# A change to a kernel

A Trainium2 kernel in raw Bass. Each change is traced through the code before it is run; then its result is given, and at the end why.

## The inputs

From the reference program:

~~~python
D_MODEL = 1024
BATCH = 1
SEQ = 2048
DEPTH = 2
N_MIXERS = 2
N_ATTN_LAYERS = (DEPTH + 1) // 2
N_REC_LAYERS = DEPTH // 2
HEAD_DIM = 64
N_HEADS = D_MODEL // HEAD_DIM
N_KV_HEADS = 2
GROUP = N_HEADS // N_KV_HEADS
ATTN_WIDTH = N_HEADS * HEAD_DIM
KV_WIDTH = N_KV_HEADS * HEAD_DIM
ATTN_IN = 2 * ATTN_WIDTH + 2 * KV_WIDTH
WINDOW = 128
ATTN_BLOCK = 128
ROPE_THETA = 500000.0
ROPE_DIM = HEAD_DIM // 4
REC_HEADS = 8
REC_KEY_DIM = 128
REC_VALUE_DIM = D_MODEL // REC_HEADS
FORGET_DIM = REC_HEADS * REC_KEY_DIM
REC_WIDTH = REC_HEADS * REC_VALUE_DIM
REC_IN = 2 * FORGET_DIM + 2 * REC_WIDTH
REC_CHUNK = 32
NORM_EPS = 1e-6
DEPTH_2 = 1
D_MIX = D_MODEL
GLA_HEADS = 4
GLA_DK = 64
GLA_DV = 128
GLA_KW = GLA_HEADS * GLA_DK
GLA_VW = GLA_HEADS * GLA_DV
GLA_GATE_RANK = 16
GLA_TAU = 16.0
GLA_CHUNK = 64
RWKV_HEAD = 64
RWKV_W = D_MIX - GLA_VW
RWKV_HEADS = RWKV_W // RWKV_HEAD
RWKV_DECAY_RANK = 64
RWKV_A_RANK = 64
RWKV_GN_EPS = 64e-5
GLA_IN = sum(GLA_SPLITS)
def setup_inputs(seed=0):
    out = dict(first_inputs(seed))
    for name, value in second_inputs(seed + 1).items():
        if name != "x":
            out[name + "_2"] = value
    return out
def setup_inputs(seed=0):
    import zlib
    import numpy as np
    out = dict(_drawn_inputs(seed))
    spreads = {}
    factors = {'attn_sinks': 5.612,
     'rec_gnorm_w': 3.957,
     'gla_gate_bias_2': 4.971,
     'gla_norm_w_2': 4.459,
     'rwkv_w_up_2': 4.257,
     'rwkv_a0_2': 6.77,
     'rwkv_k_k_2': 4.081,
     'rwkv_k_a_2': 3.382,
     'rwkv_ln_w_2': 4.76,
     'rwkv_ln_b_2': 22.312}
    for name, (base, spread) in spreads.items():
        noise = np.random.default_rng([zlib.crc32(name.encode()), seed]).standard_normal(out[name].shape)
        drawn = base * np.exp(spread * noise) if base else spread * noise
        out[name] = __import__('jax').numpy.asarray(drawn.astype(out[name].dtype))
    for name, factor in factors.items():
        out[name] = (out[name] * factor).astype(out[name].dtype)
    return out
~~~

## The kernel

This version passes the check below. Parts that the changes do not touch are left out, as marked.

~~~python
import itertools
from contextlib import ExitStack
import numpy as np
import concourse.bass as bass
from concourse import mybir
F32 = mybir.dt.float32
F32R = mybir.dt.float32r
I32 = mybir.dt.int32
I8 = mybir.dt.int8
ACT = mybir.ActivationFunctionType
ALU = mybir.AluOpType
AX = mybir.AxisListType
P = 128
T = 2048
D = 1024
NT = T // P
KC = D // P
G = 512
NG = T // G
# ... lines 20 to 22 left out
NKV = 2
# ... lines 24 to 57 left out
def constant_tables():
# ... lines 59 to 61 left out
    col = np.arange(G)[None, :] + 0 * s
# ... lines 63 to 79 left out
    cols, spans, at, off = [], {}, {}, 0
    for phase, parts in phases.items():
        start, at[phase] = off, {}
# ... lines 83 to 103 left out
    def did(self, name):
        assert self.names[(self.n - self.base) % len(self.names)] == name, (name, self.names)
        self.n += 1
        return self.sem, self.each
    def by(self, name, unit=0):
        assert unit >= 0, (name, unit)
        return self.sem, self.each * (self.base + unit * len(self.names) + self.names.index(name) + 1)
# ... lines 111 to 119 left out
        before = self.order[i - len(self.aps)] if i >= len(self.aps) else None
        return self.place[what], before
    def at(self, *what):
        return self.place[what]
# ... lines 124 to 141 left out
def act(e, out, a, f, bias=0.0, scale=1.0, accum=None):
    if accum is None:
        return e.activation(out, a, f, bias=bias, scale=scale)
    return e.activation(out, a, f, bias=bias, scale=scale, accum_out=accum)
# ... lines 146 to 149 left out
class Core:
    def __init__(self, nc, ctx, ins, spans, at):
        self.nc, self.ctx, self.ins, self.table = nc, ctx, ins, None
        self.pe, self.act, self.dve, self.pool, self.sp = nc.tensor, nc.scalar, nc.vector, nc.gpsimd, nc.sync
        self.every, self.stores, self.known = [], [], {}
        self.before, self.freed, self.ready = [], [], []
        self.bank = [ctx.enter_context(nc.psum_tensor(f"bank{i}", [P, 512], F32))[:, :] for i in range(8)]
        sb = lambda n, w, dt=F32: ctx.enter_context(nc.sbuf_tensor(n, [P, w], dt))
        whole = lambda n: sb(n, KC * T)[:, :].rearrange("p (c t) -> p c t", c=KC)
        at_byte = nc.sbuf_base
        self.hT, self.hT_cut = whole("hT"), self.second_name("hT_cut", KC * T, at_byte, KC)
        at_byte = nc.sbuf_base
        self.oT, self.oT_cut = whole("oT"), self.second_name("oT_cut", KC * T, at_byte, KC)
        self.spans, self.at = spans, at
# ... lines 164 to 169 left out
        self.arena = sb("arena", self.arena_words)
# ... lines 171 to 181 left out
    def cols(self, name):
        o, w = COLUMNS[name]
        return self.columns[:, o:o + w]
    def room(self, words):
        a = self.arena[:, self.used:self.used + words]
        self.used += words
        assert self.used <= self.arena_words, self.used
        return a
    def room_cut(self, words):
        at = self.used
# ... lines 192 to 202 left out
    def loads(self, name):
        return self.steps(name, "in", each=16)
    def phase(self):
        self.before = [s.end() for s in self.every if s.n]
# ... lines 207 to 213 left out
    def ln(self, out, a, bias=0.0, scale=1.0):
# ... lines 215 to 218 left out
    def tanh(self, out, a, bias=0.0, scale=1.0):
        self.table = "tanh"
        return act(self.act, out, a, ACT.Tanh, bias, scale)
# ... lines 222 to 228 left out
def norm_steps(k):
    s = {"act": k.steps("norm_squares", "sq"), "dve": k.steps("norm_scale", "mean", "scaled"),
         "pool": k.steps("norm_root", "root"), "pe": k.steps("norm_turned", "t0", "t1"),
         "hT": k.steps("hT_written", "h0", "h1")}
# ... lines 233 to 235 left out
    b, before = banks.take(f"h{half}", tile)
# ... lines 237 to 242 left out
def keep_rows(k, S, banks, nw, tile, half):
    v = k.dve
    v.wait_ge(*S["pe"].by(f"t{half}", tile))
    v.tensor_tensor(k.hT[:, 4 * half:4 * half + 4, tile * P:(tile + 1) * P],
                    banks.at(f"h{half}", tile).rearrange("p (c t) -> p c t", c=4),
                    bc(nw[:, 4 * half:4 * half + 4], 2, P), ALU.mult).then_inc(*S["hT"].did(f"h{half}"))
def attention(k):
    k.phase()
    pe, a, v, pool, sp = k.pe, k.act, k.dve, k.pool, k.sp
    w_in = k.ins["attn_w_in"][0]
    x_in = k.ins["x"][0]
# ... lines 254 to 258 left out
    U = 4 * NT
    cols = lambda g: slice(g * G, (g + 1) * G)
    rows_1 = k.room(KC * G).rearrange("p (c n) -> p c n", c=KC)
    w_at = [k.room_cut(2 * 2 * WB) for _ in range(WN)]
    raw = [x[0].rearrange("p (s c n) -> p s c n", s=2, c=2)[:, 0] for x in w_at]
    w_lo, w_hi = ([x[1].rearrange("p (s c n) -> p s c n", s=2, c=2)[:, s] for x in w_at] for s in range(2))
    q_rows = [k.hT[:, :, cols(3)], rows_1, k.oT[:, :, cols(3)], k.hT[:, :, cols(0)]]
# ... lines 266 to 278 stand in the diff
    csv, snv = (x.rearrange("p (n f) -> p n f", f=RH) for x in (cs, sn))
    k_pair = [k.room(NKV * 2 * P).rearrange("p (g s t) -> p g s t", g=NKV, s=2) for _ in range(2)]
    kd, ab = k.room(2 * P), k.room(2 * 18 * ROPE)
    qT = k.room(8 * P)
    prob, probT = k.rooms(2, QUAD * 2 * P), k.rooms(2, QUAD * 2 * P)
    stat = k.rooms(3, 6 * QUAD)
# ... lines 285 to 291 stand in the diff
    h_a, h_v = k.steps("h_rounded", "hi"), k.steps("h_rest", "lo")
    f_pe = k.steps("fill_products", "p")
    r_v = k.steps("qkv_rows", "a", "b")
    z_a, z_v = k.steps("z_tanh", "th"), k.steps("z_gated", "u", "o")
    l_v = k.steps("z_late", "m")
    set_v = k.steps("attention_columns", "nw", "zb", "hb")
# ... lines 298 to 309 left out
    def taken(kind, n):
        at = {"h0": (N["hT"], "h0"), "h1": (N["hT"], "h1"), "q0": (Qa, "q0"), "q1": (Qa, "q1"), "k": (Qa, "k"),
              "s0": (s_v, "m0"), "s1": (s_v, "m1"), "t0": (t0_a, "t"), "t1": (t1_a, "t"), "o": (o_v, "o"),
# ... lines 313 to 333 left out
    ahead = {8: [("na", 4)], 11: [("na", 5), ("nb", 4)], 14: [("nb", 5)], 17: [("na", 6)], 20: [("na", 7), ("nb", 6)],
             23: [("nb", 7)], 26: [("angles",)], 50: [("rope", 0)], 54: [("prep", 0)]}
    for c in range(KC):
        ahead[32 + 2 * c] = [("cut", 1, c)]
    beside = {}
    for g in (2, 3):
        for i in range(4):
            beside.setdefault(16 * (g - 2) + 2 + 2 * i, []).append(("na", 4 * g + i))
            beside.setdefault(16 * (g - 2) + 3 + 2 * i, []).append(("nb", 4 * g + i))
        for c in range(KC):
            beside.setdefault(16 * (g - 2) + 11 + c // 2, []).append(("cut", g, c))
    def in_turn(**does):
        def do(name, *args):
# ... lines 347 to 354 stand in the diff
            next(fill)
            for event in ahead.get(n, ()):
                do(*event)
        went = 64
        for u in range(-2, U + 1):
            step = (u + 2) % 4
            left = due(u) - went
# ... lines 362 to 375 stand in the diff
                do("rope", (u + 2) // 4 + 1)
            if step == 3 and (u + 2) // 4 + 1 < NT:
                do("prep", (u + 2) // 4 + 1)
            for _ in range(left - 3):
                next(fill)
            for event in beside.get(u, ()):
                do(*event)
            if u == U - 1:
# ... lines 384 to 392 stand in the diff
                sp.wait_ge(*f_pe.by("p", n - WN))
# ... lines 394 to 408 stand in the diff
            load_w(n)
            for t in tiles_behind.get(n, ()):
                load_x(t)
    def on_pe():
        def nb(t):
            pe.wait_ge(*N["dve"].by("scaled", t))
            for half in range(2):
# ... lines 416 to 418 left out
                for j in range(4):
                    ins = pe.transpose(b[:, j * P:(j + 1) * P], h_at(t)[:, half, j * P:(j + 1) * P], k.c("ident"))
                ins.then_inc(*N["pe"].did(f"t{half}"))
        def fill():
            for m in range(NG * blocks):
                g, b = block_of(m)
                pair = []
                for name in names_of(m):
                    bank, before = fb.take(*name)
                    if before is not None:
                        pe.wait_ge(*taken(*before))
                    pair.append(bank)
                for c in range(KC):
                    n = 4 * m + c // 2
                    hi, lo = h_hi[g][:, c, :], k.hT_cut[:, c, cols(g)]
                    wh, wl = w_hi[n % WN][:, c % 2, :], w_lo[n % WN][:, c % 2, :]
                    if b == 0:
                        pe.wait_ge(*h_v.by("lo", KC * g + c))
                    if c % 2 == 0:
                        pe.wait_ge(*w_p.by("lo", n))
                    if b < of_rows:
                        for i in range(4):
                            t0 = slice(i * P, (i + 1) * P)
                            ins = product(pe, pair[i // 2][:, i % 2 * WB:(i % 2 + 1) * WB], (hi[:, t0], lo[:, t0]), (wh, wl),
                                          start=(c == 0 and i % 2 == 0), stop=(c == KC - 1 and i % 2 == 1))
                    else:
                        for i in range(2):
                            f0 = slice(i * P, (i + 1) * P)
                            ins = product(pe, pair[i], (wh[:, f0], wl[:, f0]), (hi, lo), start=(c == 0), stop=(c == KC - 1))
                    if c % 2:
                        ins.then_inc(*f_pe.did("p"))
                    yield
        def prep(t):
# ... lines 452 to 468 left out
        def scores(u):
# ... lines 470 to 485 left out
        def turn(u):
# ... lines 487 to 506 left out
                                    pair[:, s, par, :, :], start=(s == first), stop=(s == 1))
            ins.then_inc(*o_pe.did("o"))
        in_turn(nb=nb, fill=fill, prep=prep, scores=scores, turn=turn, values=values)
    def on_act():
        def rounded(n):
            if n < NG * PAIRS:
# ... lines 513 to 520 stand in the diff
            if c == 0:
                a.wait_ge(*N["hT"].by("h1", 4 * g + 3))
                if g >= 2:
                    a.wait_ge(*ended(blocks * (g - 1) - 1))
            act(a, h_hi[g][:, c, :], k.hT[:, c, cols(g)], ACT.Copy).then_inc(*h_a.did("hi"))
        def tanh(m, i):
            g, b = block_of(m)
            if b < of_rows:
                return
            f = 2 * (b - of_rows) + i
            n = g * KC + f
            if n == 0:
                a.wait_ge(*set_v.by("hb"))
            a.wait_ge(*ended(m))
# ... lines 535 to 543 stand in the diff
                if n >= 8 and n % 8 < 2:
                    tanh(n // 8 - 1, n % 8)
                yield
            for i in range(2):
                tanh(NG * blocks - 1, i)
        def angles():
            for i, out in enumerate((sn, cs)):
                a.wait_ge(*rope_v.by(f"r4{i}"))
                act(a, out, k.oT[:, 7, 3 * NT * RH:4 * NT * RH], ACT.Sin).then_inc(*rope_a.did(("sin", "cos")[i]))
        def prep(t):
# ... lines 554 to 562 left out
        def scores(u):
# ... lines 564 to 566 left out
            for h in range(QUAD):
                e = act(a, prob4(u)[:, h, lo:], prob4(u)[:, h, lo:], ACT.Exp, bias=ng[:, h:h + 1], accum=rs[:, h:h + 1])
# ... lines 569 to 571 left out
        def turn(u):
            for s in range(0 if u >= 4 else 1, 2):
                if s:
                    a.wait_ge(*t1_pe.by("t", u))
                else:
                    a.wait_ge(*t0_pe.by("t", u - 4))
                if u >= 2 and s == (0 if u >= 4 else 1):
# ... lines 579 to 585 stand in the diff
            pool.wait_ge(*N["dve"].by("mean", t))
            pool.tensor_tensor(st[:, s0 + 2:s0 + 3], st[:, s0 + 1:s0 + 2], k.eps_col(-0.5), ALU.pow).then_inc(*N["pool"].did("root"))
        def rest(n):
            if n < NG * PAIRS:
                pool.wait_ge(*w_a.by("hi", n))
# ... lines 591 to 604 stand in the diff
            pos, ang, turn, red = (k.oT[:, 7, i * n:(i + 1) * n] for i in range(4))
            v.wait_ge(*p_got.by("in"))
            v.tensor_copy(pos[:, 0:NT], pos_i).then_inc(*rope_v.did("pos"))
            v.wait_ge(*t_got.by("in"))
            v.wait_ge(*rope_v.by("pos"))
            v.tensor_tensor(ang.rearrange("p (n f) -> p n f", f=RH), freq.rearrange("p (n f) -> p n f", f=RH),
                            bc(pos[:, 0:NT], 2, RH), ALU.mult).then_inc(*rope_v.did("ang"))
# ... lines 612 to 617 left out
            for i, quarter in enumerate((0.0, 0.25)):
                v.wait_ge(*rope_v.by("ang"))
                ts(v, turn, ang, float(1.0 / two_pi), ALU.mult, quarter, ALU.add).then_inc(*rope_v.did(f"t0{i}"))
                v.wait_ge(*rope_v.by(f"t0{i}"))
                ts(v, turn, turn, magic, ALU.add, -magic, ALU.add).then_inc(*rope_v.did(f"t1{i}"))
# ... lines 623 to 625 left out
                stt(v, red, turn, -hi, ang, ALU.mult, ALU.add).then_inc(*rope_v.did(f"r0{i}"))
                v.wait_ge(*rope_v.by(f"r0{i}"))
                stt(v, red, turn, -mid, red, ALU.mult, ALU.add).then_inc(*rope_v.did(f"r1{i}"))
                v.wait_ge(*rope_v.by(f"r1{i}"))
                stt(v, red, turn, -low, red, ALU.mult, ALU.add).then_inc(*rope_v.did(f"r2{i}"))
                v.wait_ge(*rope_v.by(f"r2{i}"))
                ts(v, red, red, float(quarter * two_pi), ALU.add, most, ALU.min).then_inc(*rope_v.did(f"r3{i}"))
                v.wait_ge(*rope_v.by(f"r3{i}"))
                ts(v, red, red, -most, ALU.max).then_inc(*rope_v.did(f"r4{i}"))
        def na(t):
            s0 = 4 * (t % 2)
            v.wait_ge(*N["act"].by("sq", t))
            ts(v, st[:, s0 + 1:s0 + 2], st[:, s0:s0 + 1], 1.0 / D, ALU.mult, EPS, ALU.add).then_inc(*N["dve"].did("mean"))
            v.wait_ge(*N["pool"].by("root", t))
            ts(v, h_at(t), x_at(t), st[:, s0 + 2:s0 + 3], ALU.mult).then_inc(*N["dve"].did("scaled"))
        def nb(t):
            for half in range(2):
                keep_rows(k, N, banks, nw, t, half)
        def cut(g, c):
            v.wait_ge(*h_a.by("hi", KC * g + c))
            v.tensor_tensor(k.hT_cut[:, c, cols(g)], k.hT[:, c, cols(g)], h_hi[g][:, c, :], ALU.subtract).then_inc(*h_v.did("lo"))
        def kept(m, i):
            g, b = block_of(m)
            if b < of_rows:
# ... lines 650 to 659 left out
                v.tensor_tensor(out, fb.at(name, n).rearrange("p (i n) -> p i n", i=2),
# ... lines 661 to 664 left out
            out = z_late[:, f, :] if g == NG - 1 else k.oT[:, f, cols(g)]
            v.wait_ge(*z_a.by("th", n))
            ts(v, ub[n % 2], fb.at("z", n), zb[:, f:f + 1], ALU.add).then_inc(*z_v.did("u"))
            v.wait_ge(*z_v.by("u", n))
            stt(v, out, th[n % 2], 1.0, ub[n % 2], ALU.add, ALU.mult).then_inc(*z_v.did("o"))
            if g == NG - 1 and i == 1:
                gated.add(f // 2)
                if waiting[f // 2]:
                    t0, t1 = waiting[f // 2][0], waiting[f // 2][-1] + 1
                    o2 = k.oT[:, f - 1:f + 1, t0 * P:t1 * P]
# ... lines 675 to 677 left out
        def fill():
            for n in range(TICKS):
                if n >= 8 and n % 8 in (1, 2):
                    kept(n // 8 - 1, n % 8 - 1)
                yield
            for i in range(2):
                kept(NG * blocks - 1, i)
        def rope(t):
# ... lines 686 to 692 left out
            cb, sb = bc(csv[:, t, :], 1, NKV), bc(snv[:, t, :], 1, NKV)
            cq, sq = bc(bc(csv[:, t, :], 1, 8), 1, 2), bc(bc(snv[:, t, :], 1, 8), 1, 2)
# ... lines 695 to 722 left out
        def values(u):
            t, g, quad, _ = view(u)
            blk = 4 * g + 2 * quad
            out, bank = k.oT[:, blk:blk + 2, t * P:(t + 1) * P], banks.at("o", u)[:, 0:2 * P].rearrange("p (j q) -> p j q", j=2)
            if t // 4 < NG - 1:
                v.wait_ge(*z_v.by("o", KC * (t // 4) + blk + 1))
                v.wait_ge(*o_pe.by("o", u))
                v.tensor_tensor(out, bank, out, ALU.mult).then_inc(*o_v.did("o"))
            elif blk // 2 in gated:
                v.wait_ge(*z_v.by("o", KC * (NG - 1) + blk + 1))
                v.wait_ge(*o_pe.by("o", u))
                v.tensor_tensor(out, bank, z_late[:, blk:blk + 2, t * P - 3 * G:(t + 1) * P - 3 * G], ALU.mult).then_inc(*o_v.did("o"))
            else:
                waiting[blk // 2].append(t)
                v.wait_ge(*o_pe.by("o", u))
                v.tensor_copy(out, bank).then_inc(*o_v.did("o"))
        def scores(u):
# ... lines 740 to 759 left out
        v.tensor_copy(nw, k.cols("pre0")).then_inc(*set_v.did("nw"))
        v.tensor_copy(zb, k.cols("att_zb")).then_inc(*set_v.did("zb"))
        v.wait_ge(*set_v.by("zb"))
        ts(v, hb, zb, 0.5, ALU.mult).then_inc(*set_v.did("hb"))
        v.wait_ge(*set_v.by("hb"))
        in_turn(na=na, nb=nb, cut=cut, fill=fill, angles=angles, rope=rope, divide=divide, values=values, scores=scores)
# ... lines 766 to 773 left out
def finish_layer(k, x_in, x_out, w_out, bias, post_w, next_w, last_w, h_out=None):
# ... lines 775 to 777 left out
    pe, a, v, pool, sp = k.pe, k.act, k.dve, k.pool, k.sp
# ... lines 779 to 782 left out
    nw = k.room(KC) if next_w is not None else None
    x_at, y_at, junk, st = k.rooms(2, D), k.rooms(2, D), k.room(D), k.room(16)
# ... lines 785 to 788 left out
    x_got = [k.loads(f"x{i}_loaded") for i in range(2)]
# ... lines 790 to 808 left out
    N = {"pe": k.steps("norm_turned", "t0", "t1"), "hT": k.steps("hT_written", "h0", "h1")}
# ... lines 810 to 813 left out
    def in_turn(cut, first, rest):
        for t in range(NT):
            if t + 2 < NT:
                cut(t + 2)
            first(t)
            if t:
                rest(t - 1)
        rest(NT - 1)
    def nothing(t):
        pass
    def on_sp():
        def first(t):
# ... lines 826 to 829 left out
            sp.dma_start(x_at[t % 2], x_in[t * P:(t + 1) * P, :]).then_inc(*x_got[t % 2].did("in"))
        def rest(t):
# ... lines 832 to 834 left out
            else:
                sp.wait_ge(*s_v.by("new", t))
                sp.dma_start(x_out[t * P:(t + 1) * P, :], x_at[t % 2]).then_inc(*stored[t % 2].did("in"))
            if h_out is not None and t % 4 == 3:
                g = t // 4
                sp.wait_ge(*N["hT"].by("h1", t))
                sp.dma_start(h_out[:, :, g * G:(g + 1) * G], k.hT[:, :, g * G:(g + 1) * G]).then_inc(*h_kept[g].did("in"))
# ... lines 842 to 847 left out
        for name, at, src in rows:
# ... lines 849 to 881 left out
    def on_act():
        def cut(t):
            act(a, part(k.hT_cut, t), part(k.oT, t), ACT.Copy).then_inc(*c_a.did("hi"))
        def rest(t):
            s0, y, x = 8 * (t % 2), y_at[t % 2], x_at[t % 2]
# ... lines 887 to 892 left out
            if post_w is not None:
                a.wait_ge(*y_ok.by("y1", t))
                if t >= 1:
                    a.wait_ge(*N["pe"].by("t1", t - 1))
                act(a, junk, y, ACT.Square, accum=st[:, s0:s0 + 1]).then_inc(*s_a.did("sq0"))
            a.wait_ge(*s_v.by("new", t))
            act(a, y, x, ACT.Square, accum=st[:, s0 + 4:s0 + 5]).then_inc(*s_a.did("sq1"))
# ... lines 900 to 914 left out
    def on_pool():
        def cut(t):
            pool.wait_ge(*c_a.by("hi", t))
            pool.tensor_tensor(part(k.oT_cut, t), part(k.oT, t), part(k.hT_cut, t), ALU.subtract).then_inc(*c_p.did("lo"))
        def root(t, which):
            s0 = 8 * (t % 2) + 4 * which
# ... lines 921 to 931 left out
    def on_dve():
        def mean(t, which):
            s0 = 8 * (t % 2) + 4 * which
            v.wait_ge(*s_a.by(f"sq{which}", t))
            ts(v, st[:, s0 + 1:s0 + 2], st[:, s0:s0 + 1], 1.0 / D, ALU.mult, EPS, ALU.add).then_inc(*s_v.did(f"mean{which}"))
        def rest(t):
            s0, y, x = 8 * (t % 2), y_at[t % 2], x_at[t % 2]
# ... lines 939 to 982 left out
def recurrence(k):
    freed = k.freed
    k.phase()
    nc, pe, a, v, pool, sp = k.nc, k.pe, k.act, k.dve, k.pool, k.sp
# ... lines 987 to 1002 left out
    l0, l1, lm, bb, ab, nb = (lb[:, i * KC:(i + 1) * KC] for i in range(6))
    gn = k.room(1)
    fb, kb = Banks(k.bank[0:4]), Banks(k.bank[4:8])
# ... lines 1006 to 1009 left out
    cols = lambda g: slice(g * G, (g + 1) * G)
# ... lines 1011 to 1020 left out
    Fa = k.steps("front_scalar", "thf", "lg", "thq", "dx", "thz", "v")
# ... lines 1022 to 1029 left out
        at = {"q": (Fv, "q"), "z": (Fv, "z"), "f": (Fa, "thf"), "v": (Fa, "v")}
# ... lines 1031 to 1033 left out
        at = {"diag": (Bv, "diag"), "vt": (Ba, "vt"), "kt": (Bv, "kt"), "ds": (Bv, "st3"), "o": (Bv, "on"), "norm": (Ba, "ln")}
        s, name = at[kind] if kind in at else (Bv, kind)
        return s.by(name, u)
    def in_turn(front, back):
        run(front(0))
        for u in range(UN):
            merge((front(u + 1) if u + 1 < UN else None, 33), (back(u), 28))
# ... lines 1041 to 1200 left out
        def round_h(g, c, after=None):
# ... lines 1202 to 1474 left out
def gla(k):
    freed = k.freed
    k.phase()
    nc, pe, a, v, pool, sp = k.nc, k.pe, k.act, k.dve, k.pool, k.sp
    w_in = k.ins["w_in_2"][0]
    fb, kb = Banks(k.bank[0:3]), Banks(k.bank[3:8])
# ... lines 1481 to 1490 left out
    bias, gn = k.room(2), k.room(1)
# ... lines 1492 to 1523 left out
    Fa = k.steps("gla_front_scalar", "abs", "ex", "lp", "eb", "en", "v0", "es", "v1", "th0", "th1")
# ... lines 1525 to 1532 left out
        at = {"z0": (Fv, "z0"), "z1": (Fv, "z1"), "g": (Fv, "low"), "q": (Fv, "q"), "k": (Fv, "ks"), "v0": (Fa, "v0"), "v1": (Fa, "v1")}
# ... lines 1534 to 1536 left out
        at = {"kt": (Ba, "kt"), "s0": (Bv, "s0"), "s1": (Bv, "s1"), "d0": (Bv, "st8"), "d1": (Bv, "st8"),
              "o0": (Bv, "on0"), "o1": (Bv, "on1"), "n0": (Ba, "ln0"), "n1": (Ba, "ln1")}
        s, name = at[kind]
        return s.by(name, u)
    def in_turn(cut, front, gates, back):
        rounds = 10
        run(cut(0))
        run(front(0))
        for u in range(UN):
            late = back(u)
            ahead = itertools.chain(gates(u), front(u + 1)) if u + 1 < UN else gates(u)
            ticks, went = 49 if u + 1 < UN else 24, 0
            for n in range(rounds):
                next(late, None)
                while went * rounds < (n + 1) * ticks:
                    next(ahead, None)
                    went += 1
            run(ahead)
            run(late)
# ... lines 1556 to 1588 left out
    def on_pe():
        k.settle(pe)
        def bank(kind, u):
            b, before = fb.take(kind, u)
            if before is not None:
                pe.wait_ge(*taken_front(*before))
            return b
# ... lines 1596 to 1706 left out
    def on_act():
# ... lines 1708 to 1731 left out
        def cut(g):
# ... lines 1733 to 1860 left out
    def on_dve():
# ... lines 1862 to 1864 left out
        def rest_h(g, c):
            v.wait_ge(*h_a.by("hi", g * KC + c))
            v.tensor_tensor(lo_of(g, c), k.hT[:, c, cols_of(g)], hi_of(g, c), ALU.subtract).then_inc(*h_v.did("lo"))
        def cut(g):
# ... lines 1869 to 1872 left out
        def front(u):
            g, p = units[u]
            def gate():
                v.wait_ge(*Fa.by("abs", u))
                ts(v, t2, fb.at("g", u), bias[:, p:p + 1], ALU.add, 0.0, ALU.min).then_inc(*Fv.did("low"))
# ... lines 1878 to 1897 left out
            v.tensor_tensor(ki_at, fb.at("k", u), en, ALU.mult).then_inc(*Fv.did("ki"))
            v.tensor_tensor(ks_at, fb.at("k", u), es, ALU.mult).then_inc(*Fv.did("ks"))
# ... lines 1900 to 1903 left out
            stt(v, q_at[u % 2], fb.at("q", u), HD ** -0.5, eb_at[u % 2], ALU.mult, ALU.mult).then_inc(*Fv.did("q"))
        def gates(u):
            g, p = units[u]
            def gated(h):
                v.wait_ge(*Fa.by(f"th{h}", u))
                stt(v, k.oT[:, 2 * p + h, cols_of(g)], tz, 1.0, fb.at(f"z{h}", u), ALU.add, ALU.mult).then_inc(*Fv.did(f"z{h}"))
# ... lines 1910 to 1916 left out
        def back(u):
# ... lines 1918 to 1931 left out
            for i in range(8):
                v.wait_ge(*Bv.by(f"st{i}", u))
                stt(v, first if i == 7 else s3[:, i + 1, :], s3[:, i, :], eb_at[u % 2][:, i * CH + CH - 1:(i + 1) * CH],
                    kb.at(f"d{i % 2}", u)[:, (i // 2) * P:(i // 2 + 1) * P], ALU.mult, ALU.add).then_inc(*Bv.did(f"st{i + 1}"))
            for _ in range(5):
                yield
            for h in range(2):
# ... lines 1939 to 1943 left out
                stt(v, k.oT[:, 2 * p + h, cols_of(g)], n_at[h], gn, k.oT[:, 2 * p + h, cols_of(g)], ALU.mult, ALU.mult).then_inc(*Bv.did(f"out{h}"))
# ... lines 1945 to 1948 left out
        v.tensor_copy(bias, k.cols("gla_b")).then_inc(*set_v.did("bias"))
        v.tensor_copy(gn, k.cols("gla_gn")).then_inc(*set_v.did("gn"))
# ... lines 1951 to 1957 left out
        ins.then_inc(*set_v.did("st"))
# ... lines 1959 to 1967 left out
def delta_rule(k, h_saved):
    freed = k.freed
    k.phase()
    nc, pe, a, v, pool, sp = k.nc, k.pe, k.act, k.dve, k.pool, k.sp
    fb, cb, sb = Banks(k.bank[0:2]), Banks(k.bank[2:4]), Banks(k.bank[4:8])
    w_in = k.ins["w_in_2"][0]
    spare = k.oT[:, 0:4, :].rearrange("p c t -> p (c t)")
    at = [0]
    def room(words):
        if k.used + words <= k.arena_words:
            return k.room(words)
        at[0] += words
        assert at[0] <= 4 * T, at
        return spare[:, at[0] - words:at[0]]
# ... lines 1982 to 1985 left out
    wa, up, cols = room(G), room(512), room(80)
# ... lines 1987 to 1989 left out
    col = lambda name, i: cols[:, names[name] + i:names[name] + i + 1]
# ... lines 1991 to 1996 left out
    kf, r_at, gl, av, kat, tz = (room(G) for _ in range(6))
    vf_at = rooms(2, G)
    b_at, sq, kk_at, rk_at, tt, eb, en = (room(G) for _ in range(7))
# ... lines 2000 to 2038 left out
    Fa = k.steps("d_front_scalar", "k0", "k1", "k2", "w0", "a0", "gl", "kat", "av", "sq", "r0", "r1", "r2", "ln", "rs",
                 "al", "eb", "en", "end", "v0", "v1", "v2", "z")
# ... lines 2041 to 2052 left out
        at = {"w": (g_v, "w"), "w0": (Fa, "w0"), "a0": (Fa, "a0"), "z": (Fv, "z"), "r": (Fv, "r"), "k": (Fv, "k"), "v": (Fv, "v"),
              "ss": (Fv, "max"), "bn": (Fv, "bn"), "tr0": (Sa, "be"), "tr1": (Sa, "kv"), "m0": (Sv, "m0"), "m1": (Sv, "m1"),
              "x0": (Sv, "xz0"), "x1": (Sv, "xz1"), "l1a": (Sv, "t1"), "l1X": (Sv, "X1"), "l1Z": (Sv, "Z1"),
              "l2a": (Sv, "t2"), "l2X": (Sv, "X2"), "l2Z": (Sv, "Z2"), "lk": (Va, "lk"), "l3a": (Vv, "t3"), "l3X": (Vv, "X3"),
              "l3Z": (Vv, "Z3"), "l4a": (Vv, "t4"), "l4X": (Vv, "X4"), "l4Z": (Vv, "Z4"), "l5a": (Vv, "t5"), "l5Z": (Vv, "Z5"),
              "wu": (Va, "wu"), "gu0": (Vv, "u0"), "gu1": (Vv, "u1"), "ry0": (Va, "yi0"), "ry1": (Va, "yi1"),
# ... lines 2059 to 2061 left out
    def in_turn(cut, solve, scores, carry, front):
        rounds = 10
        run(cut(0))
        for i in range(SN + 4):
            stream = lambda f, back: f(i - back) if 0 <= i - back < SN else iter(())
            late = [stream(solve, 3), stream(scores, 2), stream(carry, 4)]
            ahead, ticks, went = stream(front, 0), 17 + (8 if i % 8 == 0 else 0), 0
            for n in range(rounds):
                for gen in late:
                    next(gen, None)
                while went * rounds < (n + 1) * ticks:
                    next(ahead, None)
                    went += 1
            for gen in late + [ahead]:
                run(gen)
# ... lines 2077 to 2093 left out
    def on_sp():
# ... lines 2095 to 2106 left out
        for g in range(NG):
            sp.dma_start(k.hT[:, :, cols_of(g)], h_saved[:, :, cols_of(g)]).then_inc(*h_got[g].did("in"))
    def on_pe():
        mm = pe.matmul
        k.settle(pe)
        def bank(from_ring, kind, n):
            b, before = from_ring.take(kind, n)
            if before is not None:
                pe.wait_ge(*taken(*before))
            return b
        def block(kind, g, p, steps, mid={}):
            n = index[kind, g, p]
            b = bank(fb, kind, g if p is None else 4 * g + p)
# ... lines 2120 to 2132 left out
        def front(i):
            u = i // 2
            g, p = groups[u]
            def gates():
                if p == 0:
                    pe.wait_ge(*g_a.by("tanh", g))
# ... lines 2139 to 2145 stand in the diff
                        for m in range(2):
                            ins = mm(b[r][half(m), t0], up[half(r), p * P + m * CH:p * P + (m + 1) * CH], wa[half(r), t0], start=True, stop=True)
                        if n == 3:
                            ins.then_inc(*Fpe.did(name))
            def squares():
                b = bank(cb, "ss", u)
                pe.wait_ge(*Fa.by("sq", u))
                mm(b, k.c("head_ones"), sq, start=True, stop=True).then_inc(*Fpe.did("ss"))
            def bonus():
                b = bank(cb, "bn", u)
# ... lines 2156 to 2169 left out
        def halve(l, s, ring, steps, came, t1, vec):
            b = bank(ring, f"l{l}a", s)
# ... lines 2172 to 2179 left out
            x4 = bank(ring, f"l{l}X", s)[:, 0:SW].rearrange("p (h j t) -> p h j t", h=2, j=2) if l < 5 else None
            z4 = bank(ring, f"l{l}Z", s)[:, 0:SW].rearrange("p (h j t) -> p h j t", h=2, j=2)
# ... lines 2182 to 2193 left out
        def scores(s):
# ... lines 2195 to 2268 left out
        def carry(s):
# ... lines 2270 to 2294 left out
            pe.wait_ge(*Ca.by("sq", s))
# ... lines 2296 to 2298 left out
    def on_act():
# ... lines 2300 to 2313 left out
        def round_h(g, c):
            if g in (1, 2):
                a.wait_ge(*Fpe.by("z" if c == KC - 1 else f"z_{c}", 4 * g - 1))
            act(a, hi_of(g, c), k.hT[:, c, cols_of(g)], ACT.Copy).then_inc(*h_a.did("hi"))
        def cut(g):
# ... lines 2319 to 2321 left out
        def shifted(kind, b, slot, j, steps, tag, before, after):
# ... lines 2323 to 2326 left out
            act(a, sh[:, 1:G + 1], b, ACT.Identity, scale=col("mu", j)).then_inc(*steps.did(f"{tag}1"))
            a.wait_ge(*steps.by(f"{tag}0", (steps.n - steps.base - 1) // len(steps.names)))
            act(a, left[:, slot:slot + 1], b[:, G - 1:G], ACT.Identity, scale=col("mu", j)).then_inc(*steps.did(f"{tag}2"))
        def front(i):
            u = i // 2
            g, p = groups[u]
            def keep(kind):
# ... lines 2334 to 2338 left out
                shifted(kind, fb.at(kind, u), j, j, Fa, kind, before, Fpe.by(kind, u))
            def roots():
                a.wait_ge(*Fv.by("max", u))
                k.ln(sq, sq).then_inc(*Fa.did("ln"))
                a.wait_ge(*Fa.by("ln", u))
                act(a, sq, sq, ACT.Exp, bias=k.eps_col(NINE_LN2), scale=-0.5).then_inc(*Fa.did("rs"))
            def decays():
# ... lines 2346 to 2352 left out
                act(a, en, b_at, ACT.Exp, scale=-1.0).then_inc(*Fa.did("en"))
                a.wait_ge(*Fa.by("eb", u))
                act(a, ends[u % 4], eb.rearrange("p (n t) -> p n t", t=CH)[:, :, CH - 1], ACT.Copy).then_inc(*Fa.did("end"))
            if i % 2 == 0:
                if p == 0:
                    yield from block("w", g, None)
                    shifted("w", fb.at("w", g), 12, 12, g_a, "", Fv.by("v", u - 1) if u else None, g_pe.by("w", g))
                    a.wait_ge(*g_v.by("w", g))
                    k.tanh(wa[0:64, :], wa[0:64, :]).then_inc(*g_a.did("tanh"))
                yield from block("k", g, p)
                keep("k")
# ... lines 2364 to 2370 stand in the diff
                act(a, gl, gl, ACT.Copy, bias=-c_ln, scale=-c_ln).then_inc(*Fa.did("gl"))
                a.wait_ge(*Fa.by("a0", u))
                act(a, kat, av, ACT.Identity, bias=col("k1", p), scale=col("kh", p)).then_inc(*Fa.did("kat"))
                a.wait_ge(*Fa.by("kat", u))
                act(a, av, av, ACT.Copy, bias=0.5, scale=0.5).then_inc(*Fa.did("av"))
                a.wait_ge(*Fv.by("k", u))
                act(a, sq, kf, ACT.Square, scale=col("kk", p)).then_inc(*Fa.did("sq"))
# ... lines 2378 to 2380 left out
            else:
                yield from block("v", g, p, {2: roots, 5: decays})
                keep("v")
                turn = p == 3 and g + 1 < NG
                yield from block("z", g, p, {c: (lambda c=c: round_h(g + 1, c)) for c in range(KC)} if turn else {})
                a.wait_ge(*Fpe.by("z", u))
                k.tanh(tz, fb.at("z", u), scale=0.5).then_inc(*Fa.did("z"))
                yield
        def scores(s):
# ... lines 2390 to 2392 left out
            act(a, rh4(s)[:, :, :, 0:64], sb.at("tr0", s)[:, 0:SW].rearrange("p (j h t) -> p j h t", j=2, h=2), ACT.Copy).then_inc(*Sa.did("a"))
            act(a, tm_at[s % 2][:, 0:SW], sb.at("tr0", s)[:, SW:2 * SW], ACT.Copy).then_inc(*Sa.did("be"))
            act(a, tm_at[s % 2][:, SW:3 * SW], sb.at("tr1", s), ACT.Copy).then_inc(*Sa.did("kv"))
            yield
        def solve(s):
            a.wait_ge(*Vpe.by("lk", s))
            act(a, rh4(s)[:, :, :, 64:128], sb.at("lk", s)[:, 0:SW].rearrange("p (j h t) -> p j h t", j=2, h=2), ACT.Copy).then_inc(*Va.did("lk"))
# ... lines 2400 to 2402 left out
            act(a, wu_at, sb.at("wu", s), ACT.Copy).then_inc(*Va.did("wu"))
# ... lines 2404 to 2408 left out
            for c in range(2):
                act(a, jct(yi_at[s % 2])[:, :, c], sb.at(f"ry{c}", s)[:, P:2 * P].rearrange("p (j t) -> p j t", j=2),
                    ACT.Copy).then_inc(*Va.did(f"yi{c}"))
            yield
        def carry(s):
# ... lines 2414 to 2416 left out
            act(a, sq_at, y_at, ACT.Square).then_inc(*Ca.did("sq"))
            yield
            a.wait_ge(*Cpe.by("var", s))
            k.ln(sq_at, cb.at("var", s)[:, 0:SW], bias=k.eps_col(GN_EPS), scale=1.0 / HD).then_inc(*Ca.did("ln"))
            a.wait_ge(*Ca.by("ln", s))
            act(a, sq_at, sq_at, ACT.Exp, scale=-0.5).then_inc(*Ca.did("rs"))
# ... lines 2423 to 2427 left out
    def on_pool():
# ... lines 2429 to 2442 left out
        def front(i):
            u = i // 2
            g, p = groups[u]
            def before_decay():
# ... lines 2447 to 2449 left out
                pool.tensor_tensor(tt, b_at, gl, ALU.subtract).then_inc(*Fp.did("t"))
# ... lines 2451 to 2468 left out
    def on_dve():
        def rest_h(g, c):
            v.wait_ge(*h_a.by("hi", g * KC + c))
            v.tensor_tensor(lo_of(g, c), k.hT[:, c, cols_of(g)], hi_of(g, c), ALU.subtract).then_inc(*h_v.did("lo"))
        def cut(g):
# ... lines 2474 to 2483 left out
        def front(i):
# ... lines 2485 to 2487 left out
            def mixed(kind, out):
                v.wait_ge(*Fa.by(f"{kind}2", u))
                stt(v, out, fb.at(kind, u), col("nm", mu_of[kind] + p), sh[:, 0:G], ALU.mult, ALU.add).then_inc(*Fv.did(kind))
            def sums():
                v.wait_ge(*Fa.by("gl", u))
                v.tensor_tensor_scan(out=b_at, data0=cst("run64"), data1=gl, initial=0.0, op0=ALU.mult, op1=ALU.add).then_inc(*Fv.did("b"))
# ... lines 2494 to 2497 left out
            def most():
                v.wait_ge(*Fpe.by("ss", u))
                ts(v, sq, cb.at("ss", u), 1e-24, ALU.max, 2.0 ** 18, ALU.mult).then_inc(*Fv.did("max"))
            def unit_keys():
                v.wait_ge(*Fa.by("rs", u))
                v.wait_ge(*Fv.by("r", u))
                stt(v, kk_at, kf, col("kk", p), sq, ALU.mult, ALU.mult).then_inc(*Fv.did("kk"))
                stt(v, rk_at, r_at, col("rk", p), kat, ALU.mult, ALU.mult).then_inc(*Fv.did("rkp"))
# ... lines 2506 to 2520 left out
            def bonus():
                v.wait_ge(*Fpe.by("bn", u))
                v.wait_ge(*Fv.by("v", u))
                v.tensor_tensor(bon_at[u % 3], cb.at("bn", u), vf_at[u % 2], ALU.mult).then_inc(*Fv.did("bn"))
            if i % 2 == 0:
                if p == 0:
                    yield from block()
                    v.wait_ge(*g_a.by("2", g))
                    if u:
                        v.wait_ge(*Fpe.by("a0", u - 1))
                    stt(v, wa, fb.at("w", g), col("nm", 12), sh[:, 0:G], ALU.mult, ALU.add).then_inc(*g_v.did("w"))
                yield from block()
                if u:
                    v.wait_ge(*Fa.by("sq", u - 1))
# ... lines 2535 to 2538 left out
            else:
# ... lines 2540 to 2544 left out
                stt(v, k.oT[:, 4 + p, cols_of(g)], tz, 1.0, fb.at("z", u), ALU.add, ALU.mult).then_inc(*Fv.did("z"))
# ... lines 2546 to 2557 left out
        def scores(s):
# ... lines 2559 to 2577 left out
        def solve(s):
# ... lines 2579 to 2591 left out
            for c in range(2):
                rho = ar3(s // 2)[:, 1, SW * (s % 2):SW * (s % 2 + 1)]
                v.tensor_tensor(jct(rp_at[s % 2])[:, :, c], jct(rho)[:, :, 1 - c],
                                sb.at(f"ry{c}", s)[:, 0:P].rearrange("p (j t) -> p j t", j=2), ALU.add).then_inc(*Vv.did(f"rp{c}"))
            yield
        def carry(s):
# ... lines 2598 to 2606 left out
            v.tensor_tensor(y_at, cb.at("y", s)[:, 0:SW], yi_at[s % 2], ALU.add).then_inc(*Cv.did("y"))
            yield
            v.wait_ge(*Cpe.by("mean", s))
            stt(v, y_at, cb.at("mean", s)[:, 0:SW], -1.0 / HD, y_at, ALU.mult, ALU.add).then_inc(*Cv.did("mu"))
# ... lines 2611 to 2614 left out
            ts(v, y_at, y_at, col("lw", p), ALU.mult, col("lb", p), ALU.add).then_inc(*Cv.did("ylw"))
# ... lines 2616 to 2618 left out
            stt(v, k.oT[:, 4 + p, tok], y_at, 0.5, k.oT[:, 4 + p, tok], ALU.mult, ALU.mult).then_inc(*Cv.did("out"))
            yield
        k.settle(v)
        v.tensor_copy(cols[:, 0:off], k.columns[:, o0:o0 + off]).then_inc(*set_v.did("cols"))
        v.wait_ge(*set_v.by("cols"))
        ts(v, cols[:, off:off + 13], cols[:, 0:13], -1.0, ALU.mult, 1.0, ALU.add).then_inc(*set_v.did("nm"))
        ts(v, cols[:, names["w0"]:names["w0"] + 8], cols[:, names["w0"]:names["w0"] + 8], 0.5, ALU.mult).then_inc(*set_v.did("half"))
        ka = cols[:, names["ka"]:names["ka"] + 4]
        ts(v, cols[:, names["kh"]:names["kh"] + 4], ka, 0.5, ALU.mult).then_inc(*set_v.did("kh"))
        ts(v, cols[:, names["k1"]:names["k1"] + 4], ka, -0.5, ALU.mult, 1.0, ALU.add).then_inc(*set_v.did("k1"))
# ... lines 2629 to 2664 left out
    table, spans, at, select = constant_tables()
# ... lines 2666 to 2682 left out
~~~

## The check

Each version is built for the chip and then run in the instruction-level simulator with its race detector on. The run must end, and the outputs must be finite and agree with the reference within bounds. A version can fail by a data race, a semaphore race, a deadlock, NaN or inf, wrong values, a read of memory that it has not written, or a refusal by the build. The simulator fills memory that was never written with NaN and refuses most reads of bytes that still belong to an earlier tile. The race detector takes semaphore waits and drains, with what follows from them, as order. Queue order serves between TensorE's matmuls and transposes, except in the row-tile case below; on another engine it does not order a compute instruction's write after an earlier compute instruction's read, whatever the distance. It also counts as data races, when nothing orders them, two engines on one PSUM bank and 32-partition quadrant, reads included; two matmuls from different row tiles of one tiling mode into one bank and quadrant; and two Pool instructions in which different Q7 cores both read or both write the same 16 partitions, the cores being counted from each operand's start partition. A wait on an engine's compute instruction covers its earlier compute instructions. Most reads of SBUF or PSUM bytes last written under another tensor's name are refused, padding included.

## Change 1, to the kernel above

~~~diff
--- before.py
+++ after.py
@@ -266,13 +266,14 @@
     kv_rows = [k.room(4 * WB).rearrange("p (i n) -> p i n", i=4) for _ in range(2)]
     h_hi = [k.oT_cut[:, :, cols(2)], k.oT_cut[:, :, cols(3)], k.hT_cut[:, :, cols(0)], k.hT_cut[:, :, cols(1)]]
     z_late = k.hT[:, :, cols(2)]
-    norm_room = [k.oT[:, :, cols(1)], k.oT[:, :, cols(1)], k.oT[:, :, cols(2)], k.hT[:, :, cols(1)]]
-    x_at = lambda t: norm_room[t // 4][:, 2 * (t % 2):2 * (t % 2) + 2, :]
-    h_at = lambda t: norm_room[t // 4][:, 4 + 2 * (t % 2):6 + 2 * (t % 2), :]
+    norm_room = [k.oT[:, :, cols(1)], k.hT[:, :, cols(2)], k.oT[:, :, cols(2)], k.hT[:, :, cols(1)]]
+    room_of = lambda t: norm_room[t // 2 if t < 4 else 0 if t < 8 else t // 4]
+    x_at = lambda t: room_of(t)[:, 2 * (t % 2):2 * (t % 2) + 2, :]
+    h_at = lambda t: room_of(t)[:, 4 + 2 * (t % 2):6 + 2 * (t % 2), :]
     nw, st, zb, hb = k.room(KC), k.room(8), k.room(KC), k.room(KC)
     b_row, sinks = k.room(QKV), k.room(NH)
     cs, sn = k.room(NT * RH), k.room(NT * RH)
-    pos_i = k.hT[:, 6, 2 * G:2 * G + NT].bitcast(I32)
+    pos_i = k.oT[:, 6, 3 * G:3 * G + NT].bitcast(I32)
     o, w = k.spans["attention"]
     k.tables["attention"] = k.room(w)
     band, freq = k.c("band", "attention"), k.c("freq", "attention")
@@ -285,7 +286,7 @@
     th, ub = k.rooms(2, G), k.rooms(2, G)
     fb, banks = Banks(k.bank[0:4]), Banks(k.bank[4:8])
     N = norm_steps(k)
-    x_got = [k.loads(f"x{i}_loaded") for i in range(2)]
+    x_got = [k.loads(f"x{i}_loaded") for i in range(4)]
     b_got, s_got, p_got, t_got = (k.loads(n) for n in ("b_row_loaded", "sinks_loaded", "positions_loaded", "table_loaded"))
     w_got = [k.loads(f"wa{i}_loaded") for i in range(WN)]
     w_a, w_p = k.steps("wa_rounded", "hi"), k.steps("wa_rest", "lo")
@@ -347,8 +348,8 @@
             if name in does:
                 does[name](*args)
         fill = does["fill"]()
-        for name, t in (("na", 0), ("na", 1), ("nb", 0), ("na", 2), ("nb", 1), ("na", 3), ("nb", 2), ("nb", 3)):
-            do(name, t)
+        for name, *t in (("na", 0), ("na", 1), ("nb", 0), ("na", 2), ("nb", 1), ("na", 3), ("lead",), ("nb", 2), ("nb", 3)):
+            do(name, *t)
         for c in range(KC):
             do("cut", 0, c)
         for n in range(64):
@@ -362,14 +363,16 @@
             went = due(u)
             if 0 <= u < U:
                 do("turn", u)
+            if u + 2 < U and step:
+                do("scores", u + 2)
             for _ in range(min(2, left)):
                 next(fill)
             if -1 <= u < U - 1:
                 do("divide", u + 1)
+            if u + 2 < U and not step:
+                do("scores", u + 2)
             if u >= 1:
                 do("values", u - 1)
-            if u + 2 < U:
-                do("scores", u + 2)
             if left > 2:
                 next(fill)
             if step == 2 and (u + 2) // 4 + 1 < NT:
@@ -384,9 +387,9 @@
                 run(fill)
     def on_sp():
         def load_x(t):
-            if t >= 2:
+            if t >= 4:
                 sp.wait_ge(*N["dve"].by("scaled", t - 2))
-            sp.dma_start(x_at(t), x_in[t * P:(t + 1) * P, :].rearrange("p (c n) -> p c n", c=2)).then_inc(*x_got[t % 2].did("in"))
+            sp.dma_start(x_at(t), x_in[t * P:(t + 1) * P, :].rearrange("p (c n) -> p c n", c=2)).then_inc(*x_got[t % 4].did("in"))
         def load_w(n):
             g, b, j = n // PAIRS, n % PAIRS // 4, n % 4
             if n >= WN:
@@ -394,15 +397,15 @@
             sp.dma_start(raw[n % WN], w_in[2 * j * P:(2 * j + 2) * P, b * WB:(b + 1) * WB].rearrange(
                 "(c p) n -> p c n", p=P)).then_inc(*w_got[n % WN].did("in"))
         row = lambda out, src: sp.dma_start(out, src.unsqueeze(0).broadcast_to([P, src.shape[0]]))
-        load_x(0)
-        load_x(1)
+        for t in range(4):
+            load_x(t)
         for n in range(WN):
             load_w(n)
         sp.dma_start(pos_i, k.ins["positions"]).then_inc(*p_got.did("in"))
         sp.dma_start(k.tables["attention"], k.ins["table"][:, o:o + w]).then_inc(*t_got.did("in"))
         row(b_row, k.ins["attn_b_in"][0, 0:QKV]).then_inc(*b_got.did("in"))
         row(sinks, k.ins["attn_sinks"][0]).then_inc(*s_got.did("in"))
-        for t in range(2, 6):
+        for t in range(4, 6):
             load_x(t)
         tiles_behind = {12: (6,), 14: (7,), 41: (8, 9), 47: (10,), 51: (11,), 77: (12, 13), 83: (14,), 87: (15,)}
         for n in range(WN, NG * PAIRS):
@@ -513,8 +516,8 @@
                 a.wait_ge(*w_got[n % WN].by("in", n // WN))
                 act(a, w_hi[n % WN], raw[n % WN], ACT.Copy).then_inc(*w_a.did("hi"))
         def na(t):
-            a.wait_ge(*x_got[t % 2].by("in", t // 2))
-            if t >= 2:
+            a.wait_ge(*x_got[t % 4].by("in", t // 4))
+            if t >= 4:
                 a.wait_ge(*N["pe"].by("t1", t - 2))
             act(a, h_at(t), x_at(t), ACT.Square, accum=st[:, 4 * (t % 2):4 * (t % 2) + 1]).then_inc(*N["act"].did("sq"))
         def cut(g, c):
@@ -535,9 +538,10 @@
             if n >= 2:
                 a.wait_ge(*z_v.by("o", n - 2))
             k.tanh(th[n % 2], fb.at("z", n), bias=hb[:, f:f + 1], scale=0.5).then_inc(*z_a.did("th"))
-        def fill():
+        def lead():
             for n in range(LEAD):
                 rounded(n)
+        def fill():
             for n in range(TICKS):
                 if n % 2 == 0:
                     rounded(n // 2 + LEAD)
@@ -579,7 +583,7 @@
                     a.wait_ge(*o_pe.by("o", u - 2))
                 act(a, probT4(u)[:, s], banks.at(f"t{s}", u).rearrange("p (h q) -> p h q", h=QUAD),
                     ACT.Copy).then_inc(*(t1_a if s else t0_a).did("t"))
-        in_turn(na=na, cut=cut, fill=fill, angles=angles, prep=prep, scores=scores, turn=turn)
+        in_turn(na=na, lead=lead, cut=cut, fill=fill, angles=angles, prep=prep, scores=scores, turn=turn)
     def on_pool():
         def na(t):
             s0 = 4 * (t % 2)
@@ -591,14 +595,15 @@
                 for c in range(2):
                     ins = pool.tensor_tensor(w_lo[n % WN][:, c, :], raw[n % WN][:, c, :], w_hi[n % WN][:, c, :], ALU.subtract)
                 ins.then_inc(*w_p.did("lo"))
-        def fill():
+        def lead():
             for n in range(LEAD):
                 rest(n)
+        def fill():
             for n in range(TICKS):
                 if n % 2 == 0:
                     rest(n // 2 + LEAD)
                 yield
-        in_turn(na=na, fill=fill)
+        in_turn(na=na, lead=lead, fill=fill)
     def on_dve():
         def angles():
             n = NT * RH
@@ -2139,7 +2144,7 @@
                 if u == 0:
                     for r in range(2):
                         pe.wait_ge(*up_got[r].by("in"))
-                b = [bank(fb, "w0", u), bank(cb, "a0", u)]
+                b = [bank(sb, "w0", u), bank(cb, "a0", u)]
                 for n in range(4):
                     t0 = slice(n * P, (n + 1) * P)
                     for r, name in enumerate(("w0", "a0")):
@@ -2364,7 +2369,7 @@
                 a.wait_ge(*Fpe.by("w0", u))
                 if u:
                     a.wait_ge(*Fv.by("ka", u - 1))
-                k.tanh(gl, fb.at("w0", u), bias=col("w0", p), scale=0.5).then_inc(*Fa.did("w0"))
+                k.tanh(gl, sb.at("w0", u), bias=col("w0", p), scale=0.5).then_inc(*Fa.did("w0"))
                 a.wait_ge(*Fpe.by("a0", u))
                 k.tanh(av, cb.at("a0", u), bias=col("a0", p), scale=0.5).then_inc(*Fa.did("a0"))
                 a.wait_ge(*Fa.by("w0", u))
~~~

### Trace

1. The hunks, in the diff's order.
 - `norm_room`, `room_of`, `x_at`, `h_at`: tiles 2 and 3 move to hT columns 1024..1535. `pos_i` moves from hT chunk 6 to oT chunk 6, column 1536.
 - `x_got`: four load semaphores where there were two.
 - Opening sequence: a `lead` event goes in after `na(3)`.
 - Main loop: `scores(u + 2)` moves ahead of `values(u - 1)`, its place depending on `step`.
 - `load_x`: the first wait is at t = 4, the semaphore is `x_got[t % 4]`, and four loads are issued at once.
 - ACT `na`: the wait on `N["pe"]` starts at t = 4, and the x wait is `by("in", t // 4)`.
 - ACT and Pool: `lead` is split out of `fill`.
 - `delta_rule`: bank "w0" comes from ring `sb` (banks 4..7) instead of `fb`, in PE and in ACT.

2. Rooms. `t // 2 if t < 4 else 0 if t < 8 else t // 4` gives tiles 0,1 → 0; 2,3 → 1; 4..7 → 0; 8..11 → 2; 12..15 → 3. Tile 2 uses hT chunks 0:2 for x and 4:6 for h; tile 3 uses 2:4 and 6:8, all in columns 1024..1535. Do the kept rows overwrite them? `keep_rows` for tiles 0..7 writes hT columns 0..1023, and columns 1024.. start at tile 8, whose transposes follow those of tile 3. The bytes are disjoint in time and keep the name hT.

3. `pos_i`. Its oT chunk 6 columns 1536..1551 are also part of `h_hi[1]`, named oT_cut. The reader is `v.tensor_copy(pos[:, 0:NT], pos_i)` in `angles` at tick 26, after `p_got`. The overwriter is ACT `cut(1, 6)` at tick 44. ACT's own `angles` at tick 26 waits for `rope_v.by("r4{i}")`, which follows the copy on DVE, so the cut cannot come first. The read also sees bytes last written under oT.

4. `load_x`. Tile 4 writes oT chunks 0:2 of columns 512..1023, last read by `na(0)` on ACT and DVE. `sp.wait_ge(*N["dve"].by("scaled", 2))` covers scaled(0), and through sq(2) it covers sq(0). Tile 5 waits for scaled(3) and replaces tile 1; tile 6 waits for scaled(4) and replaces tile 4; tile 15 waits for scaled(13). Semaphore `x_got[0]` takes tiles 0, 4, 8, 12: values 16, 32, 48, 64. Tile 4's increment is issued after scaled(2), hence after ACT passed its wait for 16. No wait can be met by another load's increments.

5. `h_at` on ACT. For t = 4 the wait `by("t1", 2)` covers PE's reads of tile 0 in the same room; for t = 6, `t1` of tile 4 covers chunks 4:6. For t = 2 and 3 the room is new, so the h bytes need no wait. What else did the removed wait at t = 2, 3 order?

6. The same ACT instruction has a second output: `accum=st[:, 4 * (t % 2):4 * (t % 2) + 1]`. `st` is still `k.room(8)`, with two sets of four columns, so tile 2 writes `st[:, 0]` again and tile 3 writes `st[:, 4]` again. The reader is DVE: `ts(v, st[:, s0 + 1:s0 + 2], st[:, s0:s0 + 1], 1.0 / D, ...)`, which for tile 0 reads `st[:, 0]`.

7. Before the change, sq(2) waited for `N["pe"].by("t1", 0)`. PE's `nb(0)` waits for `scaled` of tile 0, which comes after `mean` of tile 0 on DVE. That chain ordered the new sum after the read of the old one.

8. After the change, ACT's queue opens with na(0), na(1), na(2), na(3); `nb` is not among ACT's handlers, and `lead` comes after na(3). Waits in it: `x_got[0]`, `x_got[1]`, `x_got[2]`, `x_got[3]`, each for 16. `load_x(2)` now has no wait of its own, and `x_got[2]` depends on nothing from DVE. Does any path lead from mean(0) to sq(2)? DVE's `mean` increments `N["dve"]`, on which Pool waits, and nothing waited on by ACT before sq(2) follows it. The Trainium skill's overview states that the engines run in parallel and synchronize only through semaphores.

9. So ACT's write of `st[:, 0]` for tile 2 and DVE's read of `st[:, 0]` for tile 0 are unordered. Tile 3 against mean(1) on `st[:, 4]` is the same. The other columns: mean(2) writes `st[:, 1]` after DVE's wait on root(0), and root(2) writes `st[:, 2]` after mean(2), thus after scaled(0). Only the sum column is open.

10. `lead`. ACT waits `w_got`, writes `w_hi`; Pool `rest` waits `w_a`. Both streams keep order n = 0, 1, ..., LEAD - 1, then tick by tick, so the counts in `did` stay in line. LEAD is left out.

11. Reordered `scores`. Each handler of `in_turn` sees the same sequence, and PE takes its banks in that sequence. The bodies of `scores` and much of `values` on PE are left out, so the ring's waits cannot all be followed.

12. "w0" in `sb`. PE takes `bank(sb, "w0", u)` and ACT reads `sb.at("w0", u)`, the same place. `taken` answers for "w0" with `(Fa, "w0")`, which is the tanh that reads the bank. The Trainium skill's PSUM page gives ScalarE read access. The full order of the `sb` ring is not printed.

13. Weighing. The risk in steps 11 and 12 is only possible. The unordered pair in step 8 is present in the first few instructions whatever the timing, since between ACT and DVE the detector takes only waits and drains, with what follows from them, as order. In practice mean(0) would probably read in time, so values may even be right, but the race on `st` is forecast to be reported first.

Verdict before the run: it fails with a data race (chance of passing: 4 in 100).

### Result

The version failed with a data race.

~~~text
RaceCondition: Single-core race (core 0)
WRITE(arena) without proper synchronization with prior op READ(arena) which is DVE instruction #4, but this WRITE is only synchronized with DVE instructions through #0.
Prior Instruction I-7017 : DVE TensorScalarPtr wait:S[norm_squares]>=1 out=[dt.float32@arena_set+12297:[[23784, 128], [1, 1]]] in=[dt.float32@arena_set+12296:[[23784, 128], [1, 1]], 0.0009765625, 0.000001] op0=AluOpType.mult reverse0=False op1=AluOpType.add reverse1=False apply_transpose=False is_tensor_scalar_addr=False is_scalar_tensor_tensor=False is_tensor_tensor_scan=False negate_second_output=False  update:S[norm_scale]++1
Current Instruction I-5198 : ACT Activation wait:S[x2_loaded]>=16 out=[dt.float32@hT_set+9216:[[16384, 128], [2048, 2], [1, 512]], dt.float32@arena_set+12296:[[23784, 128], [1, 1]]] in=[dt.float32@hT_set+1024:[[16384, 128], [2048, 2], [1, 512]], 0, 1, 0] func=ActivationFunctionType.Square  update:S[norm_squares]++1
~~~

## Trying a fix

Steps 6 to 9 found it: READ I-7017 is mean(0), after `norm_squares` 1; WRITE I-5198 is sq(2), after `x2_loaded` 16; both touch arena word 12296, `st[:, 0]`. Tiles 2 and 3 need ACT to wait for `mean` of t - 2, without more arena space.

~~~diff
--- before.py
+++ after.py
@@ -520,4 +520,6 @@
             if t >= 4:
                 a.wait_ge(*N["pe"].by("t1", t - 2))
+            elif t >= 2:
+                a.wait_ge(*N["dve"].by("mean", t - 2))
             act(a, h_at(t), x_at(t), ACT.Square, accum=st[:, 4 * (t % 2):4 * (t % 2) + 1]).then_inc(*N["act"].did("sq"))
         def cut(g, c):
~~~

The wait orders sq(2) after mean(0) and sq(3) after mean(1); from tile 4 on, `t1` covers this through `scaled`. No cycle arises: mean(0) needs sq(0), and mean(1) needs sq(1) and, through scaled(0), root(0), all ahead of the new waits. Counts and arena space stay the same. The risk left is a hidden fault in the moved `scores` or in the `sb` ring, whose bodies are partly left out. Chance of passing: 77 in 100.

The patched version passed the check.

The run confirms that the two added waits remove the race on `st`, in the simulator; the patched version was not run on a chip. This cures the fault and keeps all of change 1's lines. It gives up the overlap of sq(2) with mean(0), and of sq(3) with mean(1). "Tiles 2 and 3 need ACT to wait" is too strong even without more arena space: the printed `na` handlers use only three of the four columns of each set. Unless a left-out line uses them, `st[:, 3]` and `st[:, 7]` could hold the sums of tiles 2 and 3, with DVE's `mean` reading them there.

## Why change 1 failed

The deciding rule comes from the check: waits and drains, with what follows from them, order two engines. The Trainium skill's overview agrees: unsynchronized concurrent access to the same memory is a real hazard. Before the change, `if t >= 2` kept the wait for `t1`, and that wait protected the sum column as well as the h bytes. A chip could scale tile 0 by a factor taken from tile 2's sum; whether its timing would lose the race was not tested.

The trace in hindsight. The forecast of the trace was right. Step 8 decided it: no wait before sq(2) follows mean(0) on DVE; steps 6 and 7 supplied the shared column and the removed chain.

Steps 10, 11 and 12 rested on left-out lines (`LEAD`, the bodies of `scores` and `values`, the order of the `sb` ring). The patched version keeps those edits and the room changes unaltered, so the check settles those doubts in the simulator. Tile 3 against mean(1), also in step 9, was not reported; by the code it is a second instance, and the wait for t = 3 orders it too.

To carry over. When a wait is relaxed because one buffer got more slots, list every operand of that instruction, the accumulator output included, and every later access on that engine that relied on the wait. Check that each has as many slots as the new distance needs or is still ordered by another chain of waits; otherwise keep a wait for it.
